# A change to a kernel

A Trainium2 kernel in Tile. Each change is traced through the code before it is run; then its result is given, and at the end why.

## The inputs

From the reference program:

~~~python
D_MODEL = 1024
BATCH = 1
SEQ = 1024
DEPTH = 1
GRID_W = 64
CTX_LEN = 256
N_HEADS = 16
N_KV_HEADS = 4
HEAD_DIM = 64
KV_REP = N_HEADS // N_KV_HEADS
ATTN_W = N_HEADS * HEAD_DIM
KV_W = N_KV_HEADS * HEAD_DIM
Q_BLOCK = 128
ROPE_THETA = 10000.0
ROPE_AXIS_DIM = HEAD_DIM // 2
D_SSM = D_MODEL // 2
SSM_GROUP = 16
N_SSM_GROUPS = D_SSM // SSM_GROUP
SSM_STATE = 64
DT_MIN = 1e-3
DT_MAX = 1e-1
D_FF = 4 * D_MODEL
NORM_EPS = 1e-6
OFF_Q = 0
OFF_K = OFF_Q + ATTN_W
OFF_V = OFF_K + KV_W
OFF_U = OFF_V + KV_W
OFF_GA = OFF_U + D_SSM
OFF_GS = OFF_GA + D_MODEL
W_IN_COLS = OFF_GS + D_MODEL
kernel_name = 'hybrid_s5_gqa_gated_dit_block'
~~~

The reference program's inputs, by name, type and shape:

~~~text
x: float32 [1, 1024, 1024]
c: float32 [1, 1024]
ctx: float32 [1, 256, 1024]
c_ctx: float32 [1024]
w_mod: float32 [1, 1024, 6144]
b_mod: float32 [1, 6144]
norm1_g: float32 [1, 1024]
norm2_g: float32 [1, 1024]
w_in: float32 [1, 1024, 4096]
q_norm_g: float32 [1, 64]
k_norm_g: float32 [1, 64]
ssm_lambda_re: float32 [1, 2, 32, 64]
ssm_lambda_im: float32 [1, 2, 32, 64]
ssm_log_dt: float32 [1, 2, 32]
ssm_b_re: float32 [1, 2, 32, 64, 16]
ssm_b_im: float32 [1, 2, 32, 64, 16]
ssm_c_re: float32 [1, 2, 32, 16, 64]
ssm_c_im: float32 [1, 2, 32, 16, 64]
ssm_d: float32 [1, 512]
w_glu: float32 [1, 512, 512]
b_glu: float32 [1, 512]
w_br_attn: float32 [1, 1024, 1024]
w_br_ssm: float32 [1, 512, 1024]
w_out: float32 [1, 1024, 1024]
w_mlp1: float32 [1, 1024, 4096]
b_mlp1: float32 [1, 4096]
w_mlp2: float32 [1, 4096, 1024]
b_mlp2: float32 [1, 1024]
~~~

## The kernel

This version passes the check below. Parts that the changes do not touch are left out, as marked.

~~~python
from contextlib import ExitStack
import numpy as np
import concourse.bass as bass
import concourse.tile as tile
from concourse import mybir
from concourse._compat import with_exitstack
F32 = mybir.dt.float32
F32R = mybir.dt.float32r
I32 = mybir.dt.int32
AF = mybir.ActivationFunctionType
OP = mybir.AluOpType
AX = mybir.AxisListType
PSUM = bass.MemoryType.PSUM
DRAM = bass.MemoryType.DRAM
D = 1024
SEQ = 1024
CTX = 256
NH, NKV, HD = 16, 4, 64
DSSM = 512
NG, PS, GH = 32, 64, 16
DFF = 4096
EPS = 1e-6
GRID_W = 64
def rope_tables():
    half = 16
    inv = (np.float32(10000.0) ** (-np.arange(half, dtype=np.float32) / np.float32(half))).astype(np.float32)
    tok = np.arange(SEQ)
    row = (tok // GRID_W).astype(np.float32)
    col = (tok % GRID_W).astype(np.float32)
    cos = np.zeros((SEQ, 64), np.float32)
    sin = np.zeros((SEQ, 64), np.float32)
    for a, pos in enumerate((row, col)):
        ang = (pos[:, None] * inv).astype(np.float32)
        for h in range(2):
            sl = slice(a * 32 + h * 16, a * 32 + h * 16 + 16)
            cos[:, sl] = np.cos(ang)
            sin[:, sl] = np.sin(ang) * (-1.0 if h == 0 else 1.0)
    t = np.stack([cos, sin]).astype(np.float32).reshape(2, 128, 8, 64)
    return np.ascontiguousarray(t)
@with_exitstack
def block_kernel(ctx, tc, io, out, dbg=None):
    nc = tc.nc
    V, S, G, T = nc.vector, nc.scalar, nc.gpsimd, nc.tensor
    LD = nc.sync
    def pool(name, **kw):
        p = tc.tile_pool(name=name, bufs=1, **kw)
        return p
    def dump(name, ap):
        if dbg is not None:
            dbg(nc, name, ap)
    def rows(ap, r):
        while len(ap.shape) > 1:
            ap = ap[0]
        return ap.rearrange("(k p) -> k p", p=r)
    def bcast_rows(ap, n, parts=128):
        while len(ap.shape) > 1:
            ap = ap[0]
        return bass.AP(tensor=ap.tensor, offset=ap.offset, ap=[[0, parts], [1, n]])
    cst = ctx.enter_context(pool("cst"))
    wp = ctx.enter_context(pool("wp"))
    dr = ctx.enter_context(pool("dr", space=DRAM))
    ident = cst.tile([128, 128], F32, name="ident")
    V.memset(ident, 1.0)
    G.affine_select(ident, ident, pattern=[[1, 128]], compare_op=OP.is_equal, fill=0.0, base=0,
                    channel_multiplier=-1)
    w_in = io["w_in"][0]
    w_mod = io["w_mod"][0]
    R_C, R_B, R_G1, R_G2, R_B1, R_GLU = 0, 16, 64, 72, 80, 112
    NR = 116
    cnt = {"n": 0}
    def wload(src, shape):
        raw = wp.tile([128, 1024], F32, name="wr", tag="wr", bufs=3)
        LD.dma_start(raw[:, :int(np.prod(shape))].rearrange("p (a b) -> p a b", a=shape[0]), src)
        return raw
    def wtile(src, shape, scale_row=None, low=None, raw=None):
        n = int(np.prod(shape))
        if raw is None:
            raw = wload(src, shape)
        H = wp.tile([128, 1024], F32R, name="wH", tag="wH", bufs=4)
        L = wp.tile([128, 1024], F32R, name="wL", tag="wL", bufs=4)
        if scale_row is not None:
            sr = scale_row if shape[0] == 1 else scale_row[:, None, :].to_broadcast([128, shape[0], shape[1]])
            rr = raw[:, :n] if shape[0] == 1 else raw[:, :n].rearrange("p (a b) -> p a b", a=shape[0])
            V.tensor_tensor(rr, rr, sr, op=OP.mult)
        S.activation(H[:, :n], raw[:, :n], AF.Copy)
        (low or G).tensor_tensor(L[:, :n], raw[:, :n], H[:, :n], op=OP.subtract)
        return H, L
    def mm3(ps, pairs):
        n = len(pairs)
        for i, (lH, lL, rH, rL) in enumerate(pairs):
            T.matmul(ps, lH, rH, start=i == 0, stop=False)
            T.matmul(ps, lH, rL, start=False, stop=False)
            T.matmul(ps, lL, rH, start=False, stop=i == n - 1)
    def rsqrt(y, v, tmp):
        V.tensor_scalar(y.bitcast(I32), v.bitcast(I32), -0.5, 1597463007.0, op0=OP.mult, op1=OP.add)
        for _ in range(3):
            V.tensor_tensor(tmp, y, y, op=OP.mult)
            V.scalar_tensor_tensor(tmp, tmp, -0.5, v, op0=OP.mult, op1=OP.mult)
            V.scalar_tensor_tensor(y, tmp, 1.5, y, op0=OP.add, op1=OP.mult)
    hp_ = pool("hp", reuse_waits="tile")
    hpool = hp_.__enter__()
    sq_ = pool("sq", side="right", reuse_waits="tile")
    sq = sq_.__enter__()
    psA_ = pool("psA", space=PSUM, reuse_waits="tile")
    psA = psA_.__enter__()
    def mmb():
        return psA.tile([128, 512], F32, name="mm", tag="mm", bufs=3)
    def six():
        cnt["n"] ^= 1
        return mmb() if cnt["n"] else psA.tile([128, 512], F32, name="s", tag="s", bufs=3)
    def trb():
        return psA.tile([128, 512], F32, name="tr", tag="tr", bufs=2)
    hH = {}
    hL = {}
    def h_tiles(p, f):
        n = 512 if f < 2 else 256
        for k in range(8):
            hH[f, k] = p.tile([128, n], F32R, name=f"hH{f}{k}")
            hL[f, k] = p.tile([128, n], F32R, name=f"hL{f}{k}")
    h_tiles(hpool, 0)
    def h_l(t, k):
        f, i = (t // 4, t % 4) if t < 8 else (2, t - 8)
        return hH[f, k][:, i * 128:(i + 1) * 128], hL[f, k][:, i * 128:(i + 1) * 128]
    def chunk(c0, mid=None):
        ws = []
        for kp in range(4):
            if kp == 3 and mid:
                mid()
            src = w_in[kp * 256:(kp + 1) * 256, c0:c0 + 512].rearrange("(a p) n -> p a n", p=128)
            ws.append(wtile(src, (2, 512)))
        return ws
    def units(ws, ts, n=512, wide=False):
        pss = [(six() if wide else mmb()) for _ in ts]
        per = 8 // len(ws)
        w = 1024 // per
        for k in range(8):
            wH, wL = ws[k // per]
            o = slice((k % per) * w, (k % per) * w + n)
            for ps, t in zip([ps[:, :n] for ps in pss], ts):
                lH, lL = h_l(t, k)
                T.matmul(ps, lH, wH[:, o], start=k == 0, stop=False)
                T.matmul(ps, lL, wH[:, o], start=False, stop=False)
                T.matmul(ps, lH, wL[:, o], start=False, stop=k == 7)
        return pss
    a0_ = pool("a0", reuse_waits="tile")
    ptp = a0_.__enter__()
    pm_ = pool("pm", side="right", reuse_waits="tile")
    pm = pm_.__enter__()
    st_ = pool("st", side="right", reuse_waits="tile")
    st = st_.__enter__()
    rw = pm.tile([128, 128], F32, name="rw")
    x_in = io["x"][0].rearrange("(c t) d -> t c d", t=8)
    c_in = io["ctx"][0].rearrange("(c t) d -> t c d", t=8)
    NC_ = 32
    def pp(name, shape=(128, NC_), dt=F32, p=None):
        return (p or sq).tile(list(shape), dt, name=name)
    xt = {}
    def load_x(t, p, tag, bufs):
        x = p.tile([128, 1024], F32, name=tag, tag=tag, bufs=bufs)
        if t < 8:
            LD.dma_start(x, x_in[t])
        else:
            j = t - 8
            for q in range(4):
                LD.dma_start(x[32 * q:32 * q + 32], c_in[4 * j + q])
        xt[t] = x
    prow = pp("prow", (32, 3, 128), p=pm)
    ldt = pp("ldt", (32, 2), p=pm)
    dprow = pp("dprow", (16, 32), p=pm)
    load_x(0, ptp, "x0", 4)
    LD.dma_start(rw[R_C:R_C + 8], rows(io["c"], 128))
    LD.dma_start(rw[R_C + 8:R_C + 16], rows(io["c_ctx"], 128))
    LD.dma_start(rw[R_B:R_B + 48], rows(io["b_mod"], 128))
    LD.dma_start(rw[R_G1:R_G1 + 8], rows(io["norm1_g"], 128))
    LD.dma_start(rw[R_G2:R_G2 + 8], rows(io["norm2_g"], 128))
    LD.dma_start(rw[R_B1:R_B1 + 32], rows(io["b_mlp1"], 128))
    LD.dma_start(rw[R_GLU:R_GLU + 4], rows(io["b_glu"], 128))
    LD.dma_start(prow[:, 0, :], io["ssm_lambda_re"][0].rearrange("d (q r) p -> (d q) (r p)", r=2))
    LD.dma_start(prow[:, 1, :], io["ssm_lambda_im"][0].rearrange("d (q r) p -> (d q) (r p)", r=2))
    LD.dma_start(ldt, io["ssm_log_dt"][0].rearrange("d (q r) -> (d q) r", r=2))
    LD.dma_start(dprow, rows(io["ssm_d"], 32))
    for t in (1, 2, 3):
        load_x(t, ptp, "x0", 4)
    ssx = cst.tile([128, 10], F32, name="ssx")
    rsx = cst.tile([128, 10], F32, name="rsx")
    tsx = cst.tile([128, 10], F32, name="tsx")
    def tiles_of(f):
        return range(4 * f, 4 * f + 4) if f < 2 else range(8, 10)
    def norm_sq(f):
        for t in tiles_of(f):
            junk = st.tile([128, 1024], F32, name="junk", tag="junk", bufs=1)
            S.activation(junk, xt[t], AF.Square, accum_out=ssx[:, t:t + 1])
    def norm_x(f, sq=True):
        tiles = tiles_of(f)
        a, b = tiles[0], tiles[-1] + 1
        if sq:
            norm_sq(f)
        V.tensor_scalar(ssx[:, a:b], ssx[:, a:b], 1.0 / D, EPS, op0=OP.mult, op1=OP.add)
        rsqrt(rsx[:, a:b], ssx[:, a:b], tsx[:, a:b])
        for t in tiles:
            V.tensor_scalar(xt[t], xt[t], rsx[:, t:t + 1], None, op0=OP.mult)
    norm_sq(0)
    man_ = tc.manual_schedule(engines={mybir.EngineType.PE, mybir.EngineType.DVE})
    man_.__enter__()
    pt = trb()
    T.transpose(pt[:, :NR], rw[:NR], ident[:NR, :NR])
    cols = cst.tile([128, NR], F32, name="cols")
    V.tensor_copy(cols, pt[:, :NR])
    sil = cst.tile([128, 16], F32, name="sil")
    onec = cst.tile([128, 1], F32, name="onec")
    V.memset(onec, 1.0)
    S.activation(sil, pt[:, R_C:R_C + 16], AF.Silu)
    silz = ptp.tile([128, 8, 32], F32, name="silz")
    V.memset(silz, 0.0)
    V.tensor_copy(silz[:, :, 0:2], sil.rearrange("p (w k) -> p k w", w=2))
    def x_tr(f, k):
        p = trb()
        for i, t in enumerate(tiles_of(f)):
            T.transpose(p[:, i * 128:(i + 1) * 128], xt[t][:, k * 128:(k + 1) * 128], ident)
        return p
    def modulate(f, steps=0):
        n = 128 * len(tiles_of(f))
        w = 1 if f == 2 else 0
        for k in range(8):
            p = x_tr(f, k)
            S.activation(hH[f, k], p[:, :n], AF.Identity, bias=shc[:, k, w:w + 1], scale=scc[:, k, w:w + 1])
            hf = st.tile([128, 512], F32, name="hf", tag="hf", bufs=4)
            V.tensor_scalar(hf[:, :n], p[:, :n], scc[:, k, w:w + 1], shc[:, k, w:w + 1], op0=OP.mult, op1=OP.add)
            (V if k % 2 else G).tensor_tensor(hL[f, k], hf[:, :n], hH[f, k], op=OP.subtract)
            later(steps)
    shc = cst.tile([128, 8, 2], F32, name="shc")
    scc = cst.tile([128, 8, 2], F32, name="scc")
    x0T = [ptp.tile([128, 512], F32, name=f"x0T{k}") for k in range(8)]
    m1 = {}
    sel = ptp.tile([128, 4], F32, name="sel")
    iv = ident.rearrange("p (a s m) -> p a s m", a=2, s=2)
    V.tensor_tensor(sel.rearrange("p (s m) -> p s m", s=2), iv[:, 0, :, 0:2], iv[:, 1, :, 0:2], op=OP.add)
    def mod1(q, kk):
        if kk == 0:
            m1[q] = psA.tile([128, 512], F32, name="s", tag="s", bufs=3)
        w = st.tile([128, 1024], F32, name="xt", tag="xt", bufs=4) if kk else \
            wp.tile([128, 1024], F32, name="wr", tag="wr", bufs=3)
        wv = w.rearrange("p (a s n) -> p a s n", a=2, s=2)
        src = w_mod[kk * 256:(kk + 1) * 256, 0:2048].rearrange("(a p) (s n) -> p a s n", p=128, s=2)
        for a in range(2):
            LD.dma_start(wv[:, a], src[:, a, :, q * 256:(q + 1) * 256])
        for a in range(2):
            for sc in range(2):
                j = 32 * (2 * a + sc)
                T.matmul(m1[q][j:j + 32, :256], silz[:, 2 * kk + a, :], wv[:, a, sc, :],
                         start=kk == 0, stop=kk == 3, tile_position=(0, j))
    def mod1_cols(q):
        m1s = ptp.tile([128, 256], F32, name="m1s", tag="m1s", bufs=2)
        S.activation(m1s, m1[q][:, :256], AF.Copy)
        m1t = psA.tile([128, 512], F32, name="s", tag="s", bufs=3)
        for i in range(2):
            T.matmul(m1t[:, i * 4:(i + 1) * 4], m1s[:, i * 128:(i + 1) * 128], sel, start=True, stop=True)
        m1v = m1t[:, :8].rearrange("p (i s m) -> p s i m", i=2, s=2)
        ks = slice(2 * q, 2 * q + 2)
        for sc, dst in enumerate((shc, scc)):
            b0 = R_B + 8 * sc + 2 * q
            V.tensor_tensor(dst[:, ks], m1v[:, sc], cols[:, b0:b0 + 2][:, :, None].to_broadcast([128, 2, 2]),
                            op=OP.add)
        V.scalar_tensor_tensor(scc[:, ks], scc[:, ks], 1.0,
                               cols[:, R_G1 + 2 * q:R_G1 + 2 * q + 2][:, :, None].to_broadcast([128, 2, 2]),
                               op0=OP.add, op1=OP.mult)
        for k in (2 * q, 2 * q + 1):
            S.activation(hH[0, k], x0T[k], AF.Identity, bias=shc[:, k, 0:1], scale=scc[:, k, 0:1])
            V.tensor_scalar(x0T[k], x0T[k], scc[:, k, 0:1], shc[:, k, 0:1], op0=OP.mult, op1=OP.add)
            (G if k % 2 else V).tensor_tensor(hL[0, k], x0T[k], hH[0, k], op=OP.subtract)
    ga_d = dr.tile([8, 128, 1024], F32, name="ga_d")
    gs_d = dr.tile([8, 128, 1024], F32, name="gs_d")
    def gate_load(i):
        c0 = 2048 + 128 * i
        return wtile(w_in[:, c0:c0 + 128].rearrange("(a p) n -> p a n", p=128), (8, 128))
    def gate_half(i, gw, f, o=None):
        wH, wL = gw[i]
        ps = mmb()
        mm3(ps, [(wH[:, k * 128:(k + 1) * 128], wL[:, k * 128:(k + 1) * 128], hH[f, k], hL[f, k]) for k in range(8)])
        o = sp.tile([128, 512], F32, name="go", tag="go", bufs=2) if o is None else o
        S.activation(o, ps, AF.Sigmoid)
        dst = (ga_d if i < 8 else gs_d)[i % 8]
        LD.dma_start(dst[:, f * 512:(f + 1) * 512], o)
    ws_u, acc = [], []
    def w_u(q):
        ws_u.append(wtile(w_in[q * 256:(q + 1) * 256, 1536:2048].rearrange("(a p) n -> p a n", p=128), (2, 512)))
    def u_part(q, t):
        if q == 0:
            acc.append(mmb() if t < 3 else psA.tile([128, 512], F32, name="s", tag="s", bufs=3))
        wH, wL = ws_u[q]
        for k in (2 * q, 2 * q + 1):
            o = slice((k % 2) * 512, (k % 2) * 512 + 512)
            lH, lL = h_l(t, k)
            T.matmul(acc[t], lH, wH[:, o], start=k == 0, stop=False)
            T.matmul(acc[t], lL, wH[:, o], start=False, stop=False)
            T.matmul(acc[t], lH, wL[:, o], start=False, stop=k == 7)
    def x0_tr(k):
        S.activation(x0T[k], x_tr(0, k), AF.Copy)
    class Later:
        def __init__(self, e):
            self.e = e
        def __getattr__(self, nm):
            return lambda *a, **k: put_off.append((getattr(self.e, nm), a, k))
    def later(n):
        for _ in range(min(n, len(put_off))):
            fn, a, k = put_off.pop(0)
            fn(*a, **k)
    put_off = []
    W = Later(V)
    V.tensor_copy(prow[:, 2, :].rearrange("q (r p) -> q r p", r=2), ldt[:, :, None].to_broadcast([32, 2, 64]))
    ptr = trb()
    for i in range(3):
        T.transpose(ptr[:, 32 * i:32 * i + 32], prow[:, i, :], ident[:32, :32])
    T.transpose(ptr[:32, 96:112], dprow, ident[:16, :16])
    lam = pp("lam", (128, 3, NC_), p=pm)
    W.tensor_copy(lam, ptr[:, :96].rearrange("p (a b) -> p a b", a=3))
    dcol = pp("dcol", (32, 16), p=pm)
    W.tensor_copy(dcol, ptr[:32, 96:112])
    lre, lim, ldtc = lam[:, 0, :], lam[:, 1, :], lam[:, 2, :]
    deye = pp("deye", (32, 16, GH))
    e16 = pp("e16", (32, GH), p=pm)
    W.tensor_tensor(e16, ident[:32, 0:16], ident[:32, 16:32], op=OP.add)
    W.tensor_tensor(deye, dcol[:, :, None].to_broadcast([32, 16, GH]), e16[:, None, :].to_broadcast([32, 16, GH]),
                    op=OP.mult)
    MAGIC = 12582912.0
    NA = 11
    tmps = [pp(f"tp{i}", (128, NA, NC_), p=pm) for i in range(4)]
    itmp = pp("itp", (128, 4, NC_), dt=I32, p=pm)
    def vexp(o, x, m):
        xc, n, r, q = [t[:, :m] for t in tmps]
# ... lines 331 to 341 left out
    def vsincos(sn, cs, x):
# ... lines 343 to 354 left out
        W.tensor_tensor(sn, sn, r, op=OP.mult)
        W.tensor_tensor(sn, sn, r, op=OP.add)
        W.tensor_scalar(cs, h2, -1.0 / 3628800.0, None, op0=OP.mult)
        for cf in (1 / 40320.0, -1 / 720.0, 1 / 24.0, -0.5):
            W.scalar_tensor_tensor(cs, cs, cf, h2, op0=OP.add, op1=OP.mult)
        W.tensor_scalar(cs, cs, 1.0, None, op0=OP.add)
        W.tensor_scalar(t, k, 0.25, MAGIC, op0=OP.mult, op1=OP.add)
        W.tensor_scalar(t, t, -MAGIC, None, op0=OP.add)
        W.scalar_tensor_tensor(k, t, -4.0, k, op0=OP.mult, op1=OP.add)
        W.scalar_tensor_tensor(t, k, -1.0, k, op0=OP.mult, op1=OP.max)
        W.tensor_scalar(r, t, -1.0, 1.0, op0=OP.mult, op1=OP.add)
        W.tensor_scalar(t, t, -1.0, 2.0, op0=OP.mult, op1=OP.add)
        W.tensor_tensor(k, k, t, op=OP.mult)
        W.tensor_tensor(h2, cs, k, op=OP.mult)
        W.tensor_tensor(t, sn, k, op=OP.mult)
        W.tensor_tensor(cs, cs, r, op=OP.mult)
        W.tensor_tensor(sn, sn, r, op=OP.mult)
        W.tensor_tensor(cs, cs, t, op=OP.subtract)
        W.tensor_tensor(sn, sn, h2, op=OP.add)
    dt = pp("dt", (128, 1, NC_), p=pm)
    zr = pp("zr", (128, 4, NC_), p=pm)
    zi = pp("zi", (128, NA, NC_), p=pm)
    er = pp("er", (128, 4, NC_), p=pm)
    PRe = pp("PRe", (128, 9, NC_), p=pm)
    PIm = pp("PIm", (128, 9, NC_), p=pm)
    WIm = pp("WIm", (128, NA, NC_))
    WRe = pp("WRe", (128, NA, NC_))
    r8 = pp("r8")
    vexp(dt, ldtc[:, None, :], 1)
    W.tensor_tensor(zr[:, 0], lre, dt[:, 0], op=OP.mult)
    W.tensor_tensor(zi[:, 0], lim, dt[:, 0], op=OP.mult)
    W.tensor_scalar(zr[:, 1:2], zr[:, 0:1], 2.0, None, op0=OP.mult)
    W.tensor_scalar(zr[:, 2:4], zr[:, 0:2], 4.0, None, op0=OP.mult)
    for m, n in ((1, 1), (2, 2), (4, 4), (8, 3)):
        W.tensor_scalar(zi[:, m:m + n], zi[:, 0:n], float(2 ** m), None, op0=OP.mult)
    vexp(er, zr, 4)
    vsincos(WIm, WRe, zi)
    W.memset(PRe[:, 0, :], 1.0)
    W.memset(PIm[:, 0, :], 0.0)
    for i in range(4):
        W.tensor_tensor(PRe[:, 1 << i], er[:, i], WRe[:, i], op=OP.mult)
        W.tensor_tensor(PIm[:, 1 << i], er[:, i], WIm[:, i], op=OP.mult)
    W.tensor_copy(r8, er[:, 3])
    def cmul(E1, E2, oR, oI, aR, aI, bR, bI, t1, t2, t3=None, t4=None):
        t3 = t1 if t3 is None else t3
        t4 = t2 if t4 is None else t4
        E1.tensor_tensor(t1, aR, bR, op=OP.mult)
        E1.tensor_tensor(t2, aI, bI, op=OP.mult)
        E2.tensor_tensor(oR, t1, t2, op=OP.subtract)
        E1.tensor_tensor(t3, aR, bI, op=OP.mult)
        E1.tensor_tensor(t4, aI, bR, op=OP.mult)
        E2.tensor_tensor(oI, t3, t4, op=OP.add)
    for m, n in ((2, 1), (4, 3)):
        br = PRe[:, m:m + 1, :].to_broadcast([128, n, NC_])
        bi = PIm[:, m:m + 1, :].to_broadcast([128, n, NC_])
        cmul(W, W, PRe[:, m + 1:m + n + 1, :], PIm[:, m + 1:m + n + 1, :], PRe[:, 1:n + 1, :], PIm[:, 1:n + 1, :],
             br, bi, tmps[0][:, :n], tmps[1][:, :n])
    later(40)
    norm_x(0, False)
    for kk in range(4):
        mod1(0, kk)
        if kk == 2:
            w_u(0)
    x0_tr(0)
    x0_tr(1)
    u_sb = sq.tile([128, NG, 8, GH], F32, name="u_sb")
    ucT = sq.tile([128, NG, 32], F32, name="ucT")
    mod1_cols(0)
    later(5)
    todo = [(q, kk) for q in range(1, 4) for kk in range(4)]
    def ahead(n):
        for _ in range(min(n, len(todo))):
            q, kk = todo.pop(0)
            mod1(q, kk)
            if kk == 3:
                w_u(q)
    for k in range(2, 8):
        x0_tr(k)
        if k in (3, 5, 6, 7):
            ahead(1)
    for q in range(4):
        for t in range(4):
            u_part(q, t)
            ahead(1)
            later((4, 4, 4, 0)[q])
            if q < 3 and t == 1:
                mod1_cols(q + 1)
    for t in range(4):
        S.activation(u_sb[:, :, t, :], acc[t].rearrange("p (g h) -> p g h", h=GH), AF.Copy)
    for t in (4, 5, 6, 7):
        load_x(t, st, "xt", 4)
    graw = wload(w_in[:, 2048:2176].rearrange("(a p) n -> p a n", p=128), (8, 128))
    gH = ptp.tile([128, 1024], F32R, name="gH")
    gL = ptp.tile([128, 1024], F32R, name="gL")
    S.activation(gH, graw, AF.Copy)
    G.tensor_tensor(gL, graw, gH, op=OP.subtract)
    gate_half(0, {0: (gH, gL)}, 0, st.tile([128, 512], F32, name="hf", tag="hf", bufs=4))
    a0_.__exit__(None, None, None)
    hp1_ = pool("hp1", reuse_waits="tile")
    h_tiles(hp1_.__enter__(), 1)
    hc_ = pool("hc", reuse_waits="tile")
    h_tiles(hc_.__enter__(), 2)
    norm_x(1)
    modulate(1, 4)
    later(len(put_off))
    man_.__exit__(None, None, None)
    for t in (8, 9):
        load_x(t, st, "xt", 4)
    def u_units(ts):
        for ps, t in zip(units(ws_u, ts), ts):
            if t < 8:
                S.activation(u_sb[:, :, t, :], ps.rearrange("p (g h) -> p g h", h=GH), AF.Copy)
            else:
                for q in range(4):
                    S.activation(uc_sb[:, :, 4 * (t - 8) + q, :],
                                 ps[32 * q:32 * q + 32].rearrange("p (g h) -> p g h", h=GH), AF.Copy)
    u_units([4, 5])
    B_in = {}
    for nm in ("re", "im"):
        b = st.tile([128, 512], F32, name="hf", tag="hf", bufs=4).rearrange("p (n h) -> p n h", h=GH)
        src = io["ssm_b_" + nm][0].rearrange("d (q r) p h -> (r p) (d q) h", r=2)
        LD.dma_start(b, src)
        B_in[nm] = b
    PWR = pp("PWR", (128, 2, 10, 16))
    PWI = pp("PWI", (128, 2, 10, 16))
    for pw, src in ((PWR, PRe), (PWI, PIm)):
        V.memset(pw, 0.0)
        G.tensor_copy(pw[:, 0, 0:9, :], src[:, ::-1, 0:16])
        G.tensor_copy(pw[:, 1, 1:10, :], src[:, :, 16:32])
    den, fr, fi, nr = pp("den", p=pm), pp("fr", p=pm), pp("fi", p=pm), pp("nr", p=pm)
    t0 = tmps[0][:, 0]
    V.tensor_tensor(den, lre, lre, op=OP.mult)
    V.tensor_tensor(t0, lim, lim, op=OP.mult)
    V.tensor_tensor(den, den, t0, op=OP.add)
    V.reciprocal(den, den)
    V.tensor_scalar(nr, PRe[:, 1, :], -1.0, None, op0=OP.add)
    ni = PIm[:, 1, :]
    V.tensor_tensor(fr, nr, lre, op=OP.mult)
    V.tensor_tensor(t0, ni, lim, op=OP.mult)
    V.tensor_tensor(fr, fr, t0, op=OP.add)
    V.tensor_tensor(fr, fr, den, op=OP.mult)
    V.tensor_tensor(fi, ni, lre, op=OP.mult)
    V.tensor_tensor(t0, nr, lim, op=OP.mult)
    V.tensor_tensor(fi, fi, t0, op=OP.subtract)
    V.tensor_tensor(fi, fi, den, op=OP.mult)
    BbR = pp("BbR", (128, NC_, GH))
    BbI = pp("BbI", (128, NC_, GH))
    bt1, bt2 = [st.tile([128, 512], F32, name="hf", tag="hf", bufs=4).rearrange("p (n h) -> p n h", h=GH)
                for _ in range(2)]
    sh3 = [128, NC_, GH]
    cmul(V, V, BbR, BbI, B_in["re"], B_in["im"], fr[:, :, None].to_broadcast(sh3), fi[:, :, None].to_broadcast(sh3),
         bt1, bt2)
    dump("PRe", PRe)
    dump("PIm", PIm)
    dump("BbR", BbR)
    dump("BbI", BbI)
    dump("WRe", WRe)
    CT, craws = {}, {}
    for nm in ("re", "im"):
        craw = pm.tile([128, 2, 2, 128], F32, name="craw" + nm)
        src = io["ssm_c_" + nm][0].rearrange("d (o q r) h p -> d o q h r p", o=2, r=2)
# ... lines 516 to 522 left out
    for nm in ("re", "im"):
        p = trb()
        for d in range(2):
            for o in range(2):
                T.transpose(p[:, (2 * d + o) * 128:(2 * d + o) * 128 + 128], craws[nm][:, d, o, :], ident)
        V.tensor_scalar(CT[nm], p.rearrange("p (q h) -> p q h", h=GH), 1.0 if nm == "re" else -1.0, None, op0=OP.mult)
    u_units([6, 7])
    modulate(2)
    st_.__exit__(None, None, None)
    pm_.__exit__(None, None, None)
    sp1_ = pool("sp1", reuse_waits="tile")
    sp1 = sp1_.__enter__()
    NCH = 160
    def col(d, q):
        return d * 16 + q
    Et = {}
    def phasors(q2):
        ER = sp1.tile([128, 2, 2, NCH], F32, name="ER", tag="ER", bufs=2)
        EI = sp1.tile([128, 2, 2, NCH], F32, name="EI", tag="EI", bufs=2)
# ... lines 542 to 544 left out
        for k in range(8):
# ... lines 546 to 550 left out
            t1 = sp1.tile([128, 2, 2, 64], F32, name="et1", tag="et1", bufs=1)
            t2 = sp1.tile([128, 2, 2, 64], F32, name="et2", tag="et2", bufs=1)
            cmul(V, V, ER[:, :, :, m:m + n], EI[:, :, :, m:m + n], ER[:, :, :, 0:n], EI[:, :, :, 0:n], wv[0], wv[1],
                 t1[:, :, :, :n], t2[:, :, :, :n])
    def both(tab, q, n):
        return tab.rearrange("p (d q) h -> p d q h", d=2)[:, :, q:q + 1, :].to_broadcast([128, 2, n, GH])
    def pws(tab, q, i0, n):
        return tab[:, :, i0:i0 + n, q:q + 1].to_broadcast([128, 2, n, GH])
    def pair_params(q):
        X = sp1.tile([128, 2, 2, 8, GH], F32, name="X", tag="X", bufs=1)
        t1 = sp1.tile([128, 2, 8, GH], F32, name="xt1", tag="xt1", bufs=1)
        t2 = sp1.tile([128, 2, 8, GH], F32, name="xt2", tag="xt2", bufs=1)
        cmul(V, V, X[:, 0], X[:, 1], both(BbR, q, 8), both(BbI, q, 8), pws(PWR, q, 1, 8), pws(PWI, q, 1, 8), t1, t2)
        CA = sp1.tile([128, 2, 2, 10, GH], F32, name="CA", tag="CA", bufs=2)
        cr, ci, pr, pi = both(CT["re"], q, 10), both(CT["im"], q, 10), pws(PWR, q, 0, 10), pws(PWI, q, 0, 10)
        t1 = sp1.tile([128, 2, 10, GH], F32, name="ct1", tag="ct1", bufs=1)
        t2 = sp1.tile([128, 2, 10, GH], F32, name="ct2", tag="ct2", bufs=1)
# ... lines 568 to 570 left out
        t1 = sp1.tile([128, 2, 10, GH], F32, name="ct1", tag="ct1", bufs=1)
        t2 = sp1.tile([128, 2, 10, GH], F32, name="ct2", tag="ct2", bufs=1)
# ... lines 573 to 575 left out
        BB = sp1.tile([128, 2, 2, 32], F32, name="BB", tag="BB", bufs=1)
# ... lines 577 to 586 left out
    uc_sb = uc.tile([32, NG, 8, GH], F32, name="uc_sb")
# ... lines 588 to 590 left out
    for g8 in range(0, NG, 16):
        p = trb()
        for i in range(16):
            T.transpose(p[:, i * 32:(i + 1) * 32], uc_sb[:, g8 + i].rearrange("p s h -> p (s h)"),
                        ident[:32, :32])
        V.tensor_copy(ucT[:, g8:g8 + 16, :], p.rearrange("p (g c) -> p g c", c=32))
    uc_.__exit__(None, None, None)
# ... lines 598 to 604 left out
    strip_d = dr.tile([16, 32, 240], F32, name="strip_d")
    def pair_strips(q, X, CA, BB):
        XT = sp.tile([128, 2, 2, 128], F32, name="XT", tag="XT", bufs=1)
        pX = trb()
        for d in range(2):
            for r in range(2):
                T.transpose(pX[:, (2 * d + r) * 128:(2 * d + r + 1) * 128], X[:, r, d].rearrange("p s h -> p (s h)"),
                            ident)
        S.activation(XT.rearrange("p d r c -> p (d r c)"), pX, AF.Copy)
        pS = psA.tile([128, 512], F32, name="s", tag="s", bufs=3)
        for r in range(2):
            T.matmul(pS[:32, 0:128], BB[:, 0, r, :], CA[:, r, 0, 1:9, :], start=r == 0, stop=False)
        for r in range(2):
            T.matmul(pS[:32, 112:128], BB[:, 1, r, :], CA[:, r, 1, 1, :], start=False, stop=False)
        T.matmul(pS[:32, 112:128], ident[:32, :32], deye[:, q, :], start=False, stop=True)
        for r in range(2):
            T.matmul(pS[:32, 128:240], BB[:, 1, r, :], CA[:, r, 1, 2:9, :], start=r == 0, stop=r == 1)
        stp = sp.tile([32, 240], F32, name="stp", tag="stp", bufs=1)
        S.activation(stp, pS[:32, 0:240], AF.Copy)
        LD.dma_start(strip_d[q], stp)
        M0 = sp.tile([128, 2, 128], F32, name="M0", tag="M0", bufs=2)
# ... lines 626 to 630 left out
    def pair_u(q):
        Ug = sp.tile([128, 2, 192], F32, name="Ug", tag="Ug", bufs=2)
        pU = trb()
        for r in range(2):
            T.transpose(pU[:, r * 128:(r + 1) * 128], u_sb[:, 2 * q + r].rearrange("p s h -> p (s h)"), ident)
        S.activation(Ug[:, :, 32:160], pU[:, :256].rearrange("p (r c) -> p r c", r=2), AF.Copy)
        V.tensor_copy(Ug[:, :, 0:32], ucT[:, 2 * q:2 * q + 2, :])
        V.tensor_copy(Ug[:, :, 160:192], ucT[:, 2 * q:2 * q + 2, :])
        return Ug
    def pair_states(q, XT, Ug):
        pr = psA.tile([128, 512], F32, name="s", tag="s", bufs=3)
        pi = psA.tile([128, 512], F32, name="s", tag="s", bufs=3)
# ... lines 643 to 648 left out
        ER, EI = Et[q // 2]
# ... lines 650 to 652 left out
        def rt(name, n=NCH, bufs=1):
            return sp.tile([128, 2, n], F32, name=name, tag=name, bufs=bufs)
        t1, t2, t3, t4 = rt("q1"), rt("q2"), rt("q3"), rt("q4")
        V.tensor_tensor(t1, sr, er_, op=OP.mult)
        V.tensor_tensor(t2, si, ei_, op=OP.mult)
        G.tensor_tensor(t1, t1, t2, op=OP.add)
        V.tensor_tensor(t3, si, er_, op=OP.mult)
        V.tensor_tensor(t4, sr, ei_, op=OP.mult)
# ... lines 661 to 666 left out
        H = sp.tile([128, 2, 2, 128], F32, name="H", tag="H", bufs=2)
# ... lines 668 to 679 left out
    def pair_out(q, CA, M0, Ug, H):
        for r in range(2):
            py = trb() if r else psA.tile([128, 512], F32, name="s", tag="s", bufs=3)
            o = py[:, :128]
            ks = slice(64 * r, 64 * r + 64)
            T.matmul(o, Ug[:, r, 32:160], M0[:, r, :], start=True, stop=False)
            for d in range(2):
                off = 0 if d == 0 else 2
                for c in range(2):
                    hh = H[ks, c, d, :]
                    T.matmul(o, hh, CA[ks, c, d, off:off + 8, :], start=False, stop=(d == 1 and c == 1))
            S.activation(u_sb[:, 2 * q + r].rearrange("p s h -> p (s h)"), o, AF.Copy)
# ... lines 692 to 694 left out
    for q in range(16):
# ... lines 696 to 702 left out
        H = pair_states(q, XT, Ug)
# ... lines 704 to 716 left out
    y2_d = dr.tile([4, 128, 1024], F32, name="y2_d")
# ... lines 718 to 724 left out
    for t in range(8):
        y_ = yp.tile([128, 512], F32, name=f"yld{t}")
        S.activation(y_.rearrange("p (g h) -> p g h", h=GH), u_sb[:, :, 7 - t, :], AF.Gelu_apprx_tanh)
        yld.append(y_)
    for f in range(2):
        yf, gH, gL = [], [], []
        for c in range(4):
            p = trb()
            for t in range(4):
                T.transpose(p[:, t * 128:(t + 1) * 128], yld[4 * f + t][:, c * 128:(c + 1) * 128], ident)
            a = yp.tile([128, 512], F32, name="yf", tag="yf", bufs=4)
            h = yp.tile([128, 512], F32R, name="ygH", tag="ygH", bufs=4)
            l = yp.tile([128, 512], F32R, name="ygL", tag="ygL", bufs=4)
# ... lines 738 to 743 left out
        for c in range(4):
# ... lines 745 to 751 left out
            sg = yp.tile([128, 512], F32, name="sg", tag="sg", bufs=2)
            S.activation(sg, ps, AF.Sigmoid, bias=cols[:, R_GLU + c:R_GLU + c + 1])
            V.tensor_tensor(sg, sg, yf[c], op=OP.mult)
            LD.dma_start(y2_d[c][:, f * 512:(f + 1) * 512], sg)
# ... lines 756 to 759 left out
    NK = 10
    KH, K2 = [None] * 4, [None] * 4
    for h in range(4):
        if h == 3:
            Vt = kvp.tile([128, NK, 256], F32, name="Vt")
        KH[h] = kvp.tile([128, NK * 128], F32R, name=f"KH{h}")
        K2[h] = kvp.tile([65, NK * 128], F32R, name=f"K2{h}")
    def rope_tab(g, src):
        LD.dma_start(g, bcast_rows(io[src], 64))
        cs_ = rp.tile([128, 8, 64], F32, name="cos")
        sn_ = rp.tile([128, 8, 64], F32, name="sin")
# ... lines 771 to 781 left out
    gk = rp.tile([128, 64], F32, name="gk")
    tab = rope_tab(gk, "k_norm_g")
    def norm_rope(us, nh):
        n = nh * 64
        m = nh * len(us)
        vv = rp.tile([128, 16], F32, name="vv", tag="vv", bufs=2)[:, :m]
        yy = rp.tile([128, 16], F32, name="yy", tag="yy", bufs=2)[:, :m]
        tt = rp.tile([128, 16], F32, name="tt", tag="tt", bufs=2)[:, :m]
        for i, (ps, t, o) in enumerate(us):
            sq = rp.tile([128, 512], F32, name="sq", tag="sq", bufs=1)
# ... lines 792 to 797 left out
        for i, (ps, t, o) in enumerate(us):
            qn = rp.tile([128, 512], F32, name="qn", tag="qn", bufs=2)
# ... lines 800 to 807 left out
            t1 = rp.tile([128, 512], F32, name="t1", tag="t1", bufs=1)
# ... lines 809 to 817 left out
    def k_prep(tiles):
        c0 = tiles[0] * 128
        n = 128 * len(tiles)
        for pr_ in range(2):
            p = trb()
            for i, t in enumerate(tiles):
                T.transpose(p[:, i * 128:(i + 1) * 128], ksb[t][:, pr_ * 128:(pr_ + 1) * 128], ident)
            w = slice(c0, c0 + n)
            ha, hb = 2 * pr_, 2 * pr_ + 1
# ... lines 827 to 832 left out
    for ts in ([0, 1], [2], [3], [8], [9], [4, 5], [6, 7]):
        late = ts[0] in (4, 6)
        us = []
        for ps, t in zip(units(ws, ts, 256 if late else 512, True), ts):
            if late:
                ksb[t] = Vt[:, t, :]
            else:
                S.activation(Vt[:, t, :], ps[:, 256:512], AF.Copy)
                ksb[t] = rp.tile([128, 256], F32, name="ksb", tag="ksb", bufs=6)
# ... lines 842 to 849 left out
    for h in range(4):
        S.activation(K2[h][64:65, :], ident[0:1, 0:1].to_broadcast([1, NK * 128]), AF.Copy, scale=-1.0)
    qe_ = pool("qe", side="right", reuse_waits="tile")
    qe = qe_.__enter__()
    rp_ = pool("rq", reuse_waits="tile")
    rp = rp_.__enter__()
    gq = rp.tile([128, 64], F32, name="gq")
    tab = rope_tab(gq, "q_norm_g")
    q_d = dr.tile([8, 128, 1024], F32, name="q_d")
    steps = [(p, f) for p in range(8) for f in range(2)]
    NS = len(steps)
    QQ = {}
    def msb():
        return trb()
    def mxb():
        return psA.tile([128, 512], F32, name="s", tag="s", bufs=3)
    def qprep(s):
        p_, f = steps[s]
        ql = qe.tile([128, 4, 128], F32, name="ql", tag="ql", bufs=2)
        LD.dma_start(ql, q_d[4 * f:4 * f + 4, :, p_ * 128:(p_ + 1) * 128].rearrange("t p c -> p t c"))
        Q1 = qe.tile([128, 2, 512], F32R, name="Q1", tag="Q1", bufs=3)
        Q2 = qe.tile([65, 2, 512], F32R, name="Q2", tag="Q2", bufs=3)
        QQ[s] = (Q1, Q2, qe.tile([128, 8, 3], F32, name="m3", tag="m3", bufs=2))
        yield
        tr = msb()
        for i in range(4):
            T.transpose(tr[:, i * 128:(i + 1) * 128], ql[:, i, :], ident)
        S.activation(Q1[0:64, 0], tr[0:64], AF.Copy)
        S.activation(Q1[64:128, 1], tr[64:128], AF.Copy)
# ... lines 879 to 883 left out
    def maxima(s):
# ... lines 885 to 902 left out
        def fin():
            mm_ = qe.tile([128, 8], F32, name="mm_", tag="mm_", bufs=2)
            V.tensor_reduce(mm_, m3, axis=AX.X, op=OP.max)
            tr = msb()
            T.transpose(tr[:8, :128], mm_, ident)
            mr = qe.tile([8, 128], F32R, name="mr", tag="mr", bufs=2)
            S.activation(mr, tr[:8, :128], AF.Copy)
            LD.dma_start(Q2[64:65].bitcast(F32).rearrange("o j (t c) -> o (j t) c", c=128), mr.bitcast(F32))
        return [mx(t, c) for t in range(4) for c in range(3) if c < 2 or t % 2 == 0], fin
    ROWS = True
    ms = []
    for n in range(2):
        ws = chunk(512 * n)
        for ts in ([0, 1], [2], [3], [4], [5], [6, 7]) if n == 0 else ([0, 1], [2], [3], [4], [5], [6], [7]):
            us = [(ps, t, rp.tile([128, 512], F32, name="qo", tag="qo", bufs=2)) for ps, t in zip(units(ws, ts, wide=n == 0), ts)]
# ... lines 918 to 956 left out
    ones = ap.tile([128, 64], F32, name="ones")
    V.memset(ones, 1.0)
    Ps = [ap.tile([128, 1024], F32, name=f"P{i}") for i in range(6)]
    rl_ = al.tile([128, 512], F32, name="rl")
    lrow_ = al.tile([128, 512], F32, name="lrow")
    pv2 = [al.tile([128, 512], F32, name=f"pvs{i}") for i in range(2)]
    lc2 = [al.tile([128, 8], F32, name=f"lcol{i}") for i in range(2)]
    aD = al.tile([128, 1024], F32, name="aD")
    def mxb():
        return psB.tile([128, 512], F32, name="mx", tag="mx", bufs=3)
    msb = mxb
    l_d = dr.tile([NS, 2, 512], F32, name="l_d")
    PP = {}
    ST = {}
    def scores(s, kt, mid=None):
# ... lines 972 to 974 left out
        sT = psB.tile([128, 1024], F32, name="sT", tag="sT", bufs=2)
# ... lines 976 to 983 left out
        P = Ps[(s * NK + kt) % 6]
        S.activation(P, sT, AF.Exp, scale=HD ** -0.5)
        PP[s, kt] = P
    def values(s, kt):
        kv = steps[s][0] // 2
        if kt == 0:
            pv = psB.tile([128, 512], F32, name="pv", tag="pv", bufs=1)
            accP = ap.tile([128, 1024], F32, name="accP", tag="accP", bufs=2)
            accD = ap.tile([128, 1024], F32, name="accD", tag="accD", bufs=1) if s % 2 == 0 else aD
            ST[s] = (pv, accP, accD)
        pv, accP, accD = ST[s]
        P = PP[s, kt]
# ... lines 996 to 1004 left out
    def take(s):
        pv, accP, accD = ST[s]
        pvs = pv2[s % 2]
        S.activation(pvs, pv, AF.Copy)
        ST[s] = (pvs, accP, accD)
    def add_rows(s, i):
        accP, accD = ST[s][-2:]
        V.tensor_tensor(accD, PP[s, 8] if i == 0 else accD, PP[s, 9] if i == 0 else accP, op=OP.add)
    def sums(s, lp=None):
        pvs, _, accD = ST[s]
        lp = msb() if lp is None else lp
        for j in range(2):
            T.matmul(lp[64 * j:64 * j + 64, :], ones, accD[:, j * 512:(j + 1) * 512], start=True, stop=True)
        lrow = lrow_
        S.activation(lrow, lp, AF.Copy)
        lcol = lc2[s % 2]
        for j in range(2):
            LD.dma_start(lcol[64 * j:64 * j + 64], lrow[64 * j:64 * j + 1, :])
        ST[s] = (pvs, lcol)
    def inverse(s):
        pvs, lcol = ST[s]
        V.reciprocal(lcol, lcol)
        LD.dma_start(l_d[s].rearrange("j (p e) -> (j p) e", e=8), lcol)
        rl = rl_
        for j in range(2):
            LD.dma_start(rl[64 * j:64 * j + 64], bcast_rows(l_d[s][j], 512, 64))
        ST[s] = (pvs, rl)
    def finish(s, E=G):
        p_, f = steps[s]
        pvs, rl = ST[s]
        a_ = ao.tile([128, 512], F32, name=f"at{p_}{f}")
        at[p_, f] = a_
        E.tensor_tensor(a_, pvs, rl, op=OP.mult)
        dump(f"at{p_}{f}", a_)
    m2_d = dr.tile([4, 1, 1024], F32, name="m2_d")
    m2 = {}
    def mod2(i, acc=None, row=None, ps=None):
        sec, k = i // 10, i % 10
        if acc is None:
            if k == 0:
                m2["acc"] = wp.tile([128, 1024], F32, name="wL", tag="wL", bufs=4)
            acc = m2["acc"]
        c = slice((sec + 2) * 1024, (sec + 3) * 1024)
        if k < 8:
            w = wp.tile([128, 1024], F32, name="wr", tag="wr", bufs=3)
            LD.dma_start(w, w_mod[k * 128:(k + 1) * 128, c])
            if k == 0:
                V.tensor_scalar(acc, w, sil[:, k:k + 1], None, op0=OP.mult)
            else:
                V.scalar_tensor_tensor(acc, w, sil[:, k:k + 1], acc, op0=OP.mult, op1=OP.add)
        else:
            h = slice((k - 8) * 512, (k - 7) * 512)
            if k == 8:
                w = wp.tile([128, 1024], F32, name="wr", tag="wr", bufs=3)
# ... lines 1059 to 1066 left out
    def wbr_raw(d):
        return wtile(io["w_br_ssm"][0][:, d * 128:(d + 1) * 128].rearrange("(a p) n -> p a n", p=128), (4, 128))
    def early(i):
# ... lines 1070 to 1072 left out
        elif i < 2:
            tg = ("wH", "wL")[i]
            for cc in range(2):
                y = wp.tile([128, 1024], F32, name=tg, tag=tg, bufs=4)
# ... lines 1077 to 1081 left out
    MK = (4,)
    m2_todo = list(range(10))
    ORDER = {mybir.EngineType.PE, mybir.EngineType.DVE, mybir.EngineType.Activation, mybir.EngineType.Pool}
# ... lines 1085 to 1116 left out
    def split(hi, lo, x, E):
        S.activation(hi, x, AF.Copy)
        E.tensor_tensor(lo, x, hi, op=OP.subtract)
# ... lines 1120 to 1130 left out
    def mmc():
        return psC.tile([128, 512], F32, name="mm", tag="mm", bufs=6)
    def trc():
        return psC.tile([128, 512], F32, name="tr", tag="tr", bufs=2)
    mdp = ctx.enter_context(pool("mdp", side="right", reuse_waits="tile"))
    g2row = mdp.tile([128, 1024], F32, name="g2row")
    sh2 = mdp.tile([128, 8], F32, name="sh2")
    sc2 = mdp.tile([128, 8], F32, name="sc2")
    g1p_ = pool("g1p", side="right", reuse_waits="tile")
    g1row = g1p_.__enter__().tile([128, 1024], F32, name="g1row")
# ... lines 1141 to 1143 left out
    def y2_split(f):
        for c in range(4):
            if (c, f) == (2, 0):
                add_rows(NS - 1, 1)
            yH[c, f] = y2p.tile([128, 512], F32R, name=f"y2H{c}{f}")
            yL[c, f] = y2p.tile([128, 512], F32R, name=f"y2L{c}{f}")
            split(yH[c, f], yL[c, f], yraw[c // 2, f][:, (c % 2) * 512:(c % 2) * 512 + 512], G if c == 3 else V)
    pbs = {}
    def merge_b(d, f):
        if f == 0 and d not in wb_pre:
            wb_pre[d] = wbr_raw(d)
        wb = wb_pre[d] if f == 0 else wb_pre.pop(d)
        pbs[d, f] = mmc()
        mm3(pbs[d, f], [(wb[0][:, k * 128:(k + 1) * 128], wb[1][:, k * 128:(k + 1) * 128], yH[k, f], yL[k, f])
                        for k in range(4)])
    def wat(d):
        c = slice(d * 128, (d + 1) * 128)
        return wtile(io["w_br_attn"][0][:, c].rearrange("(a p) n -> p a n", p=128), (8, 128))
# ... lines 1162 to 1164 left out
    def gate_b(d, f):
        gs = gsp.tile([128, 512], F32, name="gs", tag="gs", bufs=6) if d < 7 else m2acc[:, f * 512:(f + 1) * 512]
        LD.dma_start(gs, gs_d[d][:, f * 512:(f + 1) * 512])
        V.tensor_tensor(gs, pbs.pop((d, f)), gs, op=OP.mult)
        ss[d, f] = gs
# ... lines 1170 to 1183 left out
    def at_split(f):
        for p_ in range(8):
            aH[p_, f] = ah.tile([128, 512], F32R, name=f"aH{p_}{f}")
            aL[p_, f] = ah.tile([128, 512], F32R, name=f"aL{p_}{f}")
            split(aH[p_, f], aL[p_, f], at[p_, f], G if p_ % 3 == 1 and p_ < 7 else V)
# ... lines 1189 to 1202 left out
    mrg = {(d, f): mg.tile([128, 512], F32, name=f"mr{d}{f}") for d in range(8) for f in range(2)}
    m2acc = mg.tile([128, 1024], F32, name="m2acc")
    m2row = mg.tile([128, 512], F32, name="m2row")
    gas = [mg.tile([128, 512], F32, name=f"ga{i}") for i in range(4)]
    mL, mH = {}, {}
    last = []
    def gate_a(d, f, pa, ga):
        V.tensor_tensor(ga, pa, ga, op=OP.mult)
        (V if d == 7 else G).tensor_tensor(mrg[d, f], ga, ss[d, f], op=OP.add)
# ... lines 1212 to 1224 left out
    def w_out_tile(n, kp):
        src = io["w_out"][0][kp * 256:(kp + 1) * 256, n * 512:(n + 1) * 512].rearrange("(a p) n -> p a n", p=128)
        return wtile(src, (2, 512), scale_row=g1row[:, n * 512:(n + 1) * 512])
# ... lines 1228 to 1241 left out
    LD.dma_start(sc2, m2_d[2].rearrange("o (k p) -> (o p) k", p=128))
    V.scalar_tensor_tensor(sc2, sc2, 1.0, cols[:, R_G2:R_G2 + 8], op0=OP.add, op1=OP.mult)
    for f in range(2):
        merge_b(7, f)
# ... lines 1246 to 1255 left out
    mHL = {(d, f): [mh.tile([128, 512], F32R, name=f"m{i}{d}{f}") for i in "HL"]
# ... lines 1257 to 1268 left out
    x2 = [x2p.tile([128, 1024], F32, name=f"x2{t}") for t in range(8)]
    gb2 = x2p.tile([128, 1024], F32, name="gb2")
    LD.dma_start(gb2, bcast_rows(io["b_mlp2"], 1024))
    h2H, h2L = {}, {}
    def h2_tiles(p, f):
        for k in range(8):
            h2H[k, f] = p.tile([128, 512], F32R, name=f"h2H{k}{f}")
            h2L[k, f] = p.tile([128, 512], F32R, name=f"h2L{k}{f}")
    h2_tiles(ctx.enter_context(pool("h2a", reuse_waits="tile")), 0)
    n2 = ctx.enter_context(pool("n2", reuse_waits="tile"))
    xs4 = [n2.tile([128, 1024], F32, name=f"xs{i}") for i in range(4)]
    ss2 = n2.tile([128, 8], F32, name="ss2")
    rs2 = n2.tile([128, 8], F32, name="rs2")
    ts2 = n2.tile([128, 8], F32, name="ts2")
# ... lines 1283 to 1285 left out
    def norm2(f):
        a, b = 4 * f, 4 * f + 4
        for t in range(a, b):
            xs[t] = xs4[t % 4]
            S.activation(xs[t], x2[t], AF.Square, accum_out=ss2[:, t:t + 1])
        V.tensor_scalar(ss2[:, a:b], ss2[:, a:b], 1.0 / D, EPS, op0=OP.mult, op1=OP.add)
        rsqrt(rs2[:, a:b], ss2[:, a:b], ts2[:, a:b])
        for t in range(a, b):
            V.tensor_scalar(xs[t], x2[t], rs2[:, t:t + 1], None, op0=OP.mult)
            dump(f"x2{t}", x2[t])
    def mod_h2(f, ks):
        for k in ks:
            p = trc()
            for i in range(4):
                T.transpose(p[:, i * 128:(i + 1) * 128], xs[4 * f + i][:, k * 128:(k + 1) * 128], ident)
            S.activation(h2H[k, f], p, AF.Identity, bias=sh2[:, k:k + 1], scale=sc2[:, k:k + 1])
            hf = n2.tile([128, 512], F32, name="hf", tag="hf", bufs=2)
            V.tensor_scalar(hf, p, sc2[:, k:k + 1], sh2[:, k:k + 1], op0=OP.mult, op1=OP.add)
            (V if k % 2 else G).tensor_tensor(h2L[k, f], hf, h2H[k, f], op=OP.subtract)
# ... lines 1305 to 1339 left out
    NB = 16
    sqs = {}
    def mlp1_tile(ft):
        w = wtile(w1[:, ft * 128:(ft + 1) * 128].rearrange("(a p) n -> p a n", p=128), (8, 128))
        sqs[ft] = [ml.tile([128, 1024], F32R, name=nm, tag=nm, bufs=4) for nm in ("sH", "sL")]
        return w
    def mlp1_half(ft, w, f):
        wH, wL = w
        sH, sL = sqs[ft]
        ps = mmc()
        mm3(ps, [(wH[:, k * 128:(k + 1) * 128], wL[:, k * 128:(k + 1) * 128], h2H[k, f], h2L[k, f])
                 for k in range(8)])
        r = ml.tile([128, 512], F32, name="r", tag="r", bufs=2)
        S.activation(r, ps, AF.Relu, bias=cols[:, R_B1 + ft:R_B1 + ft + 1])
        o = slice(f * 512, (f + 1) * 512)
        S.activation(sH[:, o], r, AF.Square)
        V.tensor_tensor(r, r, r, op=OP.mult)
        G.tensor_tensor(sL[:, o], r, sH[:, o], op=OP.subtract)
    def mlp1(b):
        for ft in (2 * b, 2 * b + 1):
            w = mlp1_tile(ft)
            for f in range(2):
                mlp1_half(ft, w, f)
    def mlp1_first():
        w = {}
        for ft in range(4):
            w[ft] = mlp1_tile(ft)
            mlp1_half(ft, w[ft], 0)
            if ft in (1, 2):
                mod_h2(1, range(4 * ft - 4, 4 * ft))
        for ft in range(4):
            mlp1_half(ft, w[ft], 1)
# ... lines 1372 to 1395 left out
_INS = ["x", "c", "ctx", "c_ctx", "w_mod", "b_mod", "norm1_g", "norm2_g", "w_in", "q_norm_g", "k_norm_g",
        "ssm_lambda_re", "ssm_lambda_im", "ssm_log_dt", "ssm_b_re", "ssm_b_im", "ssm_c_re", "ssm_c_im",
        "ssm_d", "w_glu", "b_glu", "w_br_attn", "w_br_ssm", "w_out", "w_mlp1", "b_mlp1", "w_mlp2", "b_mlp2"]
def build(shapes, dbg=None):
    import concourse.bacc as _bacc
    nc = _bacc.Bacc("TRN2", target_bir_lowering=False, num_devices=1)
    io = {n: nc.dram_tensor(f"in_{n}_dram", shapes[n], F32, kind="ExternalInput").ap() for n in _INS}
    io["rope"] = nc.dram_tensor("in_rope_dram", (2, 128, 8, 64), F32, kind="ExternalInput").ap()
    out = nc.dram_tensor("out_0_dram", (1, SEQ, D), F32, kind="ExternalOutput").ap()
    with tile.TileContext(nc) as tc:
        block_kernel(tc, io, out, dbg)
    return nc
def kernel(**inputs):
    from concourse.bass_utils import run_bass_kernel_spmd as _run
    arrays = {f"in_{n}_dram": np.ascontiguousarray(inputs[n]) for n in _INS}
    nc = build({n: arrays[f"in_{n}_dram"].shape for n in _INS})
    arrays["in_rope_dram"] = rope_tables()
    r = _run(nc, [arrays], core_ids=[0])
    return r.results[0]["out_0_dram"]
~~~

## The check

Each version is built for the chip and then run in the instruction-level simulator with its race detector on. The run must end, and the outputs must be finite and agree with the reference within bounds. A version can fail by a data race, a semaphore race, a deadlock, NaN or inf, wrong values, a read of memory that it has not written, or a refusal by the build. The simulator fills memory that was never written with NaN and refuses most reads of bytes that still belong to an earlier tile. Tile gives a tile its slot at its first write; tiles of one tag take their slots in the order in which the code first writes them, while other ready work may be reordered; a deadlock over slots is found when the kernel is built. The race detector takes semaphore waits and drains, with what follows from them, as order. Queue order serves between TensorE's matmuls and transposes, except in the row-tile case below; on another engine it does not order a compute instruction's write after an earlier compute instruction's read, whatever the distance. It also counts as data races, when nothing orders them, two engines on one PSUM bank and 32-partition quadrant, reads included; two matmuls from different row tiles of one tiling mode into one bank and quadrant; and two Pool instructions in which different Q7 cores both read or both write the same 16 partitions, the cores being counted from each operand's start partition. A wait on an engine's compute instruction covers its earlier compute instructions. Most reads of SBUF or PSUM bytes last written under another tensor's name are refused, padding included.

## Change 1, to the kernel above

~~~diff
--- before.py
+++ after.py
@@ -149,6 +149,7 @@
     st_ = pool("st", side="right", reuse_waits="tile")
     st = st_.__enter__()
     rw = pm.tile([128, 128], F32, name="rw")
+    rc = pm.tile([16, 128], F32, name="rc")
     x_in = io["x"][0].rearrange("(c t) d -> t c d", t=8)
     c_in = io["ctx"][0].rearrange("(c t) d -> t c d", t=8)
     NC_ = 32
@@ -168,19 +169,17 @@
     ldt = pp("ldt", (32, 2), p=pm)
     dprow = pp("dprow", (16, 32), p=pm)
     load_x(0, ptp, "x0", 4)
-    LD.dma_start(rw[R_C:R_C + 8], rows(io["c"], 128))
-    LD.dma_start(rw[R_C + 8:R_C + 16], rows(io["c_ctx"], 128))
+    LD.dma_start(rc[0:8], rows(io["c"], 128))
+    LD.dma_start(rc[8:16], rows(io["c_ctx"], 128))
+    load_x(1, ptp, "x0", 4)
+    LD.dma_start(prow[:, 0, :], io["ssm_lambda_re"][0].rearrange("d (q r) p -> (d q) (r p)", r=2))
+    LD.dma_start(prow[:, 1, :], io["ssm_lambda_im"][0].rearrange("d (q r) p -> (d q) (r p)", r=2))
+    load_x(2, ptp, "x0", 4)
+    LD.dma_start(ldt, io["ssm_log_dt"][0].rearrange("d (q r) -> (d q) r", r=2))
+    LD.dma_start(dprow, rows(io["ssm_d"], 32))
+    load_x(3, ptp, "x0", 4)
     LD.dma_start(rw[R_B:R_B + 48], rows(io["b_mod"], 128))
     LD.dma_start(rw[R_G1:R_G1 + 8], rows(io["norm1_g"], 128))
-    LD.dma_start(rw[R_G2:R_G2 + 8], rows(io["norm2_g"], 128))
-    LD.dma_start(rw[R_B1:R_B1 + 32], rows(io["b_mlp1"], 128))
-    LD.dma_start(rw[R_GLU:R_GLU + 4], rows(io["b_glu"], 128))
-    LD.dma_start(prow[:, 0, :], io["ssm_lambda_re"][0].rearrange("d (q r) p -> (d q) (r p)", r=2))
-    LD.dma_start(prow[:, 1, :], io["ssm_lambda_im"][0].rearrange("d (q r) p -> (d q) (r p)", r=2))
-    LD.dma_start(ldt, io["ssm_log_dt"][0].rearrange("d (q r) -> (d q) r", r=2))
-    LD.dma_start(dprow, rows(io["ssm_d"], 32))
-    for t in (1, 2, 3):
-        load_x(t, ptp, "x0", 4)
     ssx = cst.tile([128, 10], F32, name="ssx")
     rsx = cst.tile([128, 10], F32, name="rsx")
     tsx = cst.tile([128, 10], F32, name="tsx")
@@ -203,13 +202,12 @@
     man_ = tc.manual_schedule(engines={mybir.EngineType.PE, mybir.EngineType.DVE})
     man_.__enter__()
     pt = trb()
-    T.transpose(pt[:, :NR], rw[:NR], ident[:NR, :NR])
+    T.transpose(pt[:, :16], rc, ident[:16, :16])
     cols = cst.tile([128, NR], F32, name="cols")
-    V.tensor_copy(cols, pt[:, :NR])
     sil = cst.tile([128, 16], F32, name="sil")
     onec = cst.tile([128, 1], F32, name="onec")
     V.memset(onec, 1.0)
-    S.activation(sil, pt[:, R_C:R_C + 16], AF.Silu)
+    S.activation(sil, pt[:, :16], AF.Silu)
     silz = ptp.tile([128, 8, 32], F32, name="silz")
     V.memset(silz, 0.0)
     V.tensor_copy(silz[:, :, 0:2], sil.rearrange("p (w k) -> p k w", w=2))
@@ -409,14 +407,20 @@
         bi = PIm[:, m:m + 1, :].to_broadcast([128, n, NC_])
         cmul(W, W, PRe[:, m + 1:m + n + 1, :], PIm[:, m + 1:m + n + 1, :], PRe[:, 1:n + 1, :], PIm[:, 1:n + 1, :],
              br, bi, tmps[0][:, :n], tmps[1][:, :n])
-    later(40)
+    later(30)
     norm_x(0, False)
     for kk in range(4):
         mod1(0, kk)
         if kk == 2:
             w_u(0)
+    LD.dma_start(rw[R_G2:R_G2 + 8], rows(io["norm2_g"], 128))
+    LD.dma_start(rw[R_B1:R_B1 + 32], rows(io["b_mlp1"], 128))
+    LD.dma_start(rw[R_GLU:R_GLU + 4], rows(io["b_glu"], 128))
     x0_tr(0)
     x0_tr(1)
+    pt = trb()
+    T.transpose(pt[:, :NR], rw[:NR], ident[:NR, :NR])
+    V.tensor_copy(cols, pt[:, :NR])
     u_sb = sq.tile([128, NG, 8, GH], F32, name="u_sb")
     ucT = sq.tile([128, NG, 32], F32, name="ucT")
     mod1_cols(0)
@@ -455,7 +459,7 @@
     hc_ = pool("hc", reuse_waits="tile")
     h_tiles(hc_.__enter__(), 2)
     norm_x(1)
-    modulate(1, 4)
+    modulate(1, 0)
     later(len(put_off))
     man_.__exit__(None, None, None)
     for t in (8, 9):
~~~

### Trace

1. The diff, hunk by hunk.
 - New tile `rc`, [16, 128] F32, in `pm`: 512 bytes per partition.
 - `c` and `c_ctx` now land in `rc[0:8]` and `rc[8:16]`. The `prow`, `ldt`, `dprow`, x tile and `rw` loads are reordered, and three `rw` loads leave this place.
 - The first transpose reads `rc` into `pt[:, :16]`. The `cols` copy leaves. Silu reads `pt[:, :16]`.
 - `later(40)` becomes `later(30)`. The three `rw` loads for `R_G2`, `R_B1` and `R_GLU` come after `mod1(0, kk)`. A second `pt = trb()`, a transpose of `rw[:NR]` and the `cols` copy come after `x0_tr(1)`.
 - `modulate(1, 4)` becomes `modulate(1, 0)`.

2. The `rc` load and transpose. `rows(ap, 128)` gives [8, 128] for a 1024-long vector, so rows 0..7 and 8..15 of `rc` are both filled, all 128 columns. `T.transpose(pt[:, :16], rc, ident[:16, :16])` takes [16, 128] to [128, 16], with a 16 by 16 identity. All operands start at partition 0, inputs are in SBUF and the output is in PSUM. Every byte read is written under the name `rc`. The operands are legal.

3. Silu. Before, columns `R_C:R_C + 16` = 0..15 held c (0..7) and c_ctx (8..15). Now columns 0..15 of `pt` hold the same in the same order. `silz` reads `sil` as `(w k)`, w=2, k=8, unchanged. Values are kept.

4. Reordered x loads. `load_x(1..3)` use tag `x0` with 4 slots, first written in order 0, 1, 2, 3. `norm_sq(0)` comes after all four. `prow[:, 0]`, `prow[:, 1]`, `ldt` and `dprow` are all still loaded before their readers are traced. Nothing is lost.

5. The tag `tr` with 2 slots. Does the extra tile close a cycle with the manual order of PE and DVE? First uses in order: `pt` (first), `ptr`, `x_tr(0,0)`, `x_tr(0,1)`, `pt` (second).
 - `x_tr(0,0)` takes the slot of the first `pt`, whose only reader is now Silu, traced well before.
 - `x_tr(0,1)` takes the slot of `ptr`. Its readers are the `W.tensor_copy` to `lam` and to `dcol`, the first two entries of `put_off`. `later(30)` issues both before `norm_x(0, False)`, so they precede it on DVE.
 - The second `pt` takes the slot of `x_tr(0,0)`, released by the ScalarE copy to `x0T[0]`, which depends only on earlier PE work.
 - The next, `x_tr(0,2)`, takes the slot of `x_tr(0,1)`; `x_tr(0,3)` waits for the `cols` copy, a DVE instruction traced before `mod1_cols(0)`. No cycle.

6. LD queue. The late `rw` loads follow the loads of `mod1(0, 0..3)` and `w_u(0)`. `mod1(0,0)` takes a `wr` slot, kk 1..3 take `xt` slots (4 available), and `w_u(0)` takes a second `wr` slot of 3. None of these waits for the second transpose. The queue reaches the `rw` loads, so the PE wait on them can be met.

7. `later(30)` in place of `later(40)`, and `modulate(1, 0)`. `later` pops in order, so the order of deferred DVE operations is kept. With 0 steps `modulate` pops none, and `later(len(put_off))` empties the list before `man_.__exit__`. The first printed direct readers of `PRe`, `PIm` and `WRe` (`PWR`, `nr`, the dumps) come after that. `norm_x(0)` uses `ssx`, `rsx`, `tsx`, which no printed deferred line touches. The bodies of `vexp` and `vsincos` are partly left out, and no guess is made on them. This closes as a pure delay.

8. Readers of `cols` before its new write? `mod1_cols(0)` reads `cols[:, b0:b0 + 2]` and `R_G1` columns; it is traced after the copy. Between the old and the new place stand `silz`, `sel`, the SSM preparation, `norm_x` and `mod1`, none of which reads `cols`. The order holds.

9. Who writes the rows of `rw` that the second transpose reads? `T.transpose(pt[:, :NR], rw[:NR], ident[:NR, :NR])` reads partitions 0..115, since NR = 116. The writes under the name `rw` after the change:
 - `R_B`: 16..63
 - `R_G1`: 64..71
 - `R_G2`: 72..79
 - `R_B1`: 80..111
 - `R_GLU`: 112..115
 Sum: 48 + 8 + 8 + 32 + 4 = 100 rows, against 116 read. Rows 0..15 were filled by `rw[R_C:R_C + 8]` and `rw[R_C + 8:R_C + 16]`, both removed. Is there a memset of `rw`, or a copy of `rc` into it? No printed line has one; `rw` is named only in its declaration, the five loads and this transpose.

10. What lies in those rows? `rw` is the first tile of `pm`, opened on the right side after `sq`, and no printed earlier pool used that space. The bytes of partitions 0..15, 512 each, are never written and hold the simulator's NaN fill. Could the read be harmless because columns 0..15 of `cols` are no longer used? The transpose still takes partitions 0..15 as input, and the read itself is one the check fails. The Trainium skill's TensorE page describes this transpose as a matmul with transpose mode on, with data and identity as operands; if the product is a plain sum, NaN times 0 would also spread into the columns of `b_mod` and the gains. If it only moves values, NaN still reaches `cols[:, 0:16]` through the `cols` copy, which reads all 116 columns.

11. Row tile and bank questions for the added transpose. It is a full write of one `tr` bank from partition 0; its neighbours on PE are the transposes of `x_tr(0,1)` in the other bank and later `mod1_cols(0)` matmuls in `s` banks. The DVE copy is the only reader, waiting on the transpose. No race here.

12. Weighing. The buffer rotation, the load order and the deferral close. The uncovered rows 0..15 of `rw` do not: the transpose reads them on every schedule, since no writer exists. The forecast is a refused read of never-written memory at the second transpose; the rival label is NaN on the way, from the same bytes, and a small chance remains that a moving transpose carries the NaN only into unused columns unnoticed.

Verdict before the run: it reads memory that it has not written, or goes out of bounds (chance of passing: 6 in 100).

### Result

The version produced NaN or inf.

~~~text
NonfiniteError: tr_277 has 2048 nan elements, 13.793103448275861%
~~~

## Trying a fix

Steps 9 and 10 found it: `tr_277` is the second `pt`; 2048 NaN elements are 128 x 16 of 128 x 116, 13.793 percent, the columns from unwritten rows 0..15 of `rw`. A repair can write them; slicing `rw[16:]` instead would start a TensorE operand at partition 16.

~~~diff
--- before.py
+++ after.py
@@ -151,4 +151,5 @@
     rw = pm.tile([128, 128], F32, name="rw")
     rc = pm.tile([16, 128], F32, name="rc")
+    V.memset(rw[:R_B], 0.0)
     x_in = io["x"][0].rearrange("(c t) d -> t c d", t=8)
     c_in = io["ctx"][0].rearrange("(c t) d -> t c d", t=8)
~~~

The memset writes partitions 0..15 of `rw` under its own name; with the five loads all 116 rows are finite before the transpose. It starts at partition 0, adds no bytes, and touches rows disjoint from the loads. It precedes the manual schedule, so it waits on nothing there. Columns 0..15 of `cols` become zero, and no printed line reads them. The remaining risk is a second fault, hidden behind this early NaN, in the later reads or the deferred DVE order. Chance of passing: 90 in 100.

The patched version passed the check.

The pass confirms that writing rows 0 to 15 of `rw` closes the fault and that nothing hid behind it; the patched version was not run on a chip. The patch gives up no part of the change, and costs one more DVE instruction that the second transpose waits for. Keeping the two removed `rw` loads beside those of `rc` would also fill the rows; that was not run.

## Why change 1 failed

The rule is the check's: memory never written is NaN, and NaN that a later copy reads on the way, as the `cols` copy does, fails, even where no later result uses it. Before the change the two loads of c and c_ctx filled rows 0 to 15, so the one transpose of `rw[:NR]` found all 116 rows written.

On a chip rows 0 to 15 would hold stale bytes. The printed readers of `cols` start at `R_B` or later, so harm would need stale NaN or inf to spread inside the transpose, which is not settled here. Not run.

The trace in hindsight. The cause was right, but the kind of failure was not exact. Steps 9 and 10 decided it.

Step 12 is false in "a refused read of never-written memory": the read was allowed and NaN was reported in the `tr` tile. Step 10's "the read itself is one the check fails" is false for the same reason. Step 11's "a full write of one `tr` bank" is also false, though without effect here: the transpose writes `pt[:, :NR]`, 116 of the tile's 512 columns.

The result settles step 10's open doubt for the simulator: the NaN did not spread into the other 100 columns. Step 7 left the partly omitted `vexp` and `vsincos` open. The patched version keeps `later(30)` and `modulate(1, 0)` and passed, so that closure held.

To carry over. When rows of a packed tile are moved to a new tile, recount the rows still written against the rows that every remaining read of the packed tile takes, even where the resulting columns are no longer used.
